# A change to a kernel

A Trainium2 kernel in raw Bass. Each change is traced through the code before it is run; then its result is given, and at the end why.

## The inputs

From the reference program:

~~~python
D_MODEL = 1024
BATCH = 1
SEQ = 512
DEPTH = 2
GLA_HEADS = 4
GLA_DK = 64
GLA_DV = 128
GLA_GATE_RANK = 16
GLA_GATE_TEMP = 16.0
GLA_CHUNK = 64
NSA_HEADS = 8
NSA_KV_GROUPS = 2
NSA_HPG = NSA_HEADS // NSA_KV_GROUPS
NSA_DH = 64
NSA_CMP_BLOCK = 32
NSA_CMP_STRIDE = 16
NSA_CMP_HIDDEN = 128
NSA_SEL_BLOCK = 64
NSA_TOPN = 16
NSA_WINDOW = 512
NSA_QBLOCK = 128
NSA_BRANCHES = 3
SGU_WIDTH = 2 * D_MODEL
SGU_GROUPS = 8
SGU_CHUNK = 128
FFN_HIDDEN = 4 * D_MODEL
NORM_EPS = 1e-6
NEG_BIG = -1e30
POS_BIG = 1e30
EVEN_PROJ_SIZES = (GLA_HEADS * GLA_DK, GLA_HEADS * GLA_DK, GLA_HEADS * GLA_DV, GLA_GATE_RANK, GLA_HEADS * GLA_DV, NSA_HEADS * NSA_DH, NSA_KV_GROUPS * NSA_DH, NSA_KV_GROUPS * NSA_DH, NSA_KV_GROUPS * NSA_DH, NSA_KV_GROUPS * NSA_DH, NSA_KV_GROUPS * NSA_DH, NSA_KV_GROUPS * NSA_DH, NSA_HEADS * NSA_BRANCHES)
EVEN_PROJ_WIDTH = sum(EVEN_PROJ_SIZES)
EVEN_MIX_WIDTH = GLA_HEADS * GLA_DV + NSA_HEADS * NSA_DH
DEPTH_2 = 1
GRID_W = 64
HEAD_DIM = 64
def setup_inputs(seed=0):
    out = dict(first_inputs(seed))
    for name, value in second_inputs(seed + 1).items():
        if name != "x":
            out[name + "_2"] = value
    return out
def setup_inputs(seed=0):
    import zlib
    import numpy as np
    out = dict(_drawn_inputs(seed))
    spreads = {}
    factors = {'nsa_gate_b': 4.689,
     'o_ln_g': 3.8,
     'o_ln_b': 22.564,
     'ln0_b_2': 2.8,
     'b_in_2': 8.0,
     'na_rpb_2': 42.814,
     'swa_sink_2': 64.0,
     'b_out_2': 3.355,
     'ln1_b_2': 2.782,
     'b_ff1_2': 6.871,
     'b_ff2_2': 3.332,
     'ln2_b_2': 2.795}
    for name, (base, spread) in spreads.items():
        noise = np.random.default_rng([zlib.crc32(name.encode()), seed]).standard_normal(out[name].shape)
        drawn = base * np.exp(spread * noise) if base else spread * noise
        out[name] = jnp.asarray(drawn.astype(out[name].dtype))
    for name, factor in factors.items():
        out[name] = (out[name] * factor).astype(out[name].dtype)
    return out
~~~

## The kernel

This version passes the check below. Parts that the changes do not touch are left out, as marked.

~~~python
from contextlib import ExitStack
import numpy as np
import concourse.bass as bass
from concourse import mybir
F32 = mybir.dt.float32
F32R = mybir.dt.float32r
BF16 = mybir.dt.bfloat16
ACT = mybir.ActivationFunctionType
ALU = mybir.AluOpType
AX = mybir.AxisListType
P = 128
T = 512
HT = T // 2
TB = T // P
D = 1024
KC = D // P
# ... lines 17 to 19 left out
NEG = -1e30
HD = 64
GLA_CHUNK = 64
CMP_BLOCK, CMP_STRIDE, N_CMP = 32, 16, 31
CMP_STEP = 8
CMP_STEPS = CMP_BLOCK // CMP_STEP
NA_W, NA_ROWS, NA_KW = 64, 8, 16
PIECE = 8
NA_KEYS = 4 * NA_ROWS * PIECE
NA_TABLES = ((0, 0), (1, 1), (2, 1), (3, 2))
# ... lines 30 to 34 left out
BASE, NP = {}, 0
for _name, _n in STAGES:
    BASE[_name] = NP
    NP += _n
VEC, NV = {}, 0
# ... lines 40 to 48 left out
    CON[_name] = NC
    NC += _n
ITEM, NI = {}, 0
# ... lines 52 to 75 stand in the diff
GAIN = 14
def panel_reader(n):
    for name, first, count in [(s, BASE[s], c) for s, c in STAGES]:
        if first <= n < first + count:
# ... lines 80 to 82 left out
            if name == "sgu_in":
                return "gelu" if i < 16 else "dve"
# ... lines 85 to 87 left out
    raise AssertionError(n)
READS = {"act": [0], "dve": [0]}
for _n in range(NP):
# ... lines 91 to 97 stand in the diff
TAIL_AT = {"ffn0": 4, "sgu_out": 6, "ffn1": 7, "mix2_out": 9, "ffn2": 11}
NSA_FIRST, NSA_THEN = (7, 6, 4, 5), (2, 3, 0, 1)
BANK = []
for _name, _n in STAGES:
    for _j in range(_n):
        if BASE[_name] + _j in BESIDE:
            BANK.append(_j % 2)
        elif _name == "mix0_nsa":
            BANK.append(NSA_THEN[_j])
        elif _name in LED and _j < 4:
# ... lines 108 to 114 left out
        elif _name in TAIL_AT and _j >= _n - 4:
# ... lines 116 to 122 left out
V_BANKS = ((2, 3, 4, 5), (0, 1, 6, 7), (2, 3, 4, 5), (0, 1, 6, 7))
MIX_AT = {4: (0,), 5: (1,), 6: (2, 3), 7: (4,), 8: (5, 6), 9: (7,), 10: (8, 9), 11: (10,), 12: (11,), 13: (12,), 14: (13,),
          15: (14, 15)}
# ... lines 126 to 140 stand in the diff
        def sem(name):
            if name not in sems:
                sems[name] = ctx.enter_context(nc.semaphore(name))
            return sems[name]
# ... lines 145 to 152 left out
        xa = keep("xa", [P, KC, 2, T], F32R)
# ... lines 154 to 164 left out
        part = nc.alloc_sbuf_tensor_at("part", [P, T], F32, offset=misc_at)
        vecs = keep("vecs", [P, NV])
        cons = keep("cons", [P, NC])
        halfb = keep("halfb", [P, 2, P], BF16)
        lowb = keep("lowb", [P, 2, P], BF16)
        upb = keep("upb", [P, 2, P], BF16)
        stat = keep("stat", [P, 16, 16])
# ... lines 172 to 174 left out
        def at(name, shape, kb, dt=F32):
# ... lines 176 to 196 left out
        n_q = at("n_q", [P, 4, T], 16)
        n_c = at("n_c", [P, 2, T], 72)
        n_k = at("n_k", [P, 2, T], 24)
        n_v = at("n_v", [P, 2, TB, P], 28)
# ... lines 201 to 211 left out
        n_gate = at("n_gate", [P, TB, 24], 79.5)
# ... lines 213 to 225 left out
        t2 = at("t2", [P, 4, 3 * NA_KEYS], 16)
        a_vm = at("a_vm", [P, 2, T], 28)
        a_q = at("a_q", [P, 4, T], 32)
        a_k = at("a_k", [P, 4, T], 40)
        a_v = at("a_v", [P, TB, T], 48)
        w_q = at("w_q", [P, 4, T], 56)
        w_k = at("w_k", [P, 1, T], 64)
        w_v = at("w_v", [P, TB, P], 66)
        a_p = at("a_p", [P, 2, 2, T], 68)
        a_pt = at("a_pt", [P, 2, 2, T], 76)
        a_s = xf
        sig = at("sig", [P, 2 * KC, T], 32)
        xs = at("xs", [P, KC, 2, T], 32, F32R)
        ps = [ctx.enter_context(nc.psum_tensor(f"ps{i}", [P, T], F32)) for i in range(8)]
# ... lines 240 to 265 left out
        def pe_free_bank(pe, bank, n, more=0):
# ... lines 267 to 331 left out
        def pe_tail(pe, name, operand, after, inside=lambda s, q, k: None):
# ... lines 333 to 529 left out
        def act_items(act, name, dst, src, n=KC, first=0):
            for k in range(n):
                act_item(act, ITEM[name] + k, dst[:, first + k], src(ITEM[name] + k))
        def pool_items(pool, name, dst, src, n=KC, first=0):
# ... lines 534 to 630 left out
        def pe_var(pe, m, s, squares, blocks=range(KC)):
# ... lines 632 to 664 left out
        def pe_ffn(pe, s, ready, after, squares=None, tail=None, inside=lambda s, q, k: None):
# ... lines 666 to 690 left out
        def act_ffn(act, s, bias=None, r=None, squares=None):
# ... lines 692 to 735 left out
        def dve_ffn(dve, s):
# ... lines 737 to 745 left out
            def gather(g, j):
# ... lines 747 to 749 left out
                if g is first and s != "ffn2":
                    ins = nc.vector.tensor_copy(acc[:, k], src)
                else:
# ... lines 753 to 756 left out
                    ins = nc.vector.tensor_tensor(acc[:, k], acc[:, k], src, ALU.add)
                ins.then_inc(taken["dve"], 1)
            first, last = 0, 3
# ... lines 760 to 782 left out
        rows = (slice(0, HD), slice(HD, P))
        def near_keys(p, t, c):
            pieces = a_k[:, p].rearrange("d (q e x) -> d q e x", q=2, e=4)
            if c == 0:
                return pieces[:, :, t]
            if t in (0, 3):
                return pieces[:, :, 1 if t == 0 else 2]
            first = (t + 1) * 64
            return a_k[:, p, first:first + 256].rearrange("d (q x) -> d q x", q=2)[:, :, 0:64]
        def near_values(t, c):
            if c == 0:
                return a_v[:, t]
            return {0: a_v[:, 1], 1: a_vm[:, 0], 2: a_vm[:, 1], 3: a_v[:, 2]}[t]
        def by_row(tile):
            return tile.rearrange("p (r e c) -> p r e c", r=NA_ROWS, e=8)
# ... lines 798 to 860 stand in the diff
                        mm = nc.tensor.matmul(ps[2][r, t * P:(t + 1) * P], c_vbd[:, g, 3], c_pt[:, g, t], start=False,
                                              stop=t == TB - 1)
            mm.then_inc(sem("at_values"), 1)
        def pe_blocks(pe, first, blocks, operand):
            for b in blocks:
                n, k = first + b // KC, b % KC
                if k == 0:
                    pe_free(pe, n)
                    pe.wait_ge(lo_done, n + 1)
                for w, xx in ((0, 0), (0, 1), (1, 0)):
                    mm = nc.tensor.matmul(ps[BANK[n]][:, :], ring[:, n % RING, w, k * P:(k + 1) * P],
                                          operand[:, k, xx], start=(k == 0 and w == 0 and xx == 0),
                                          stop=(k == KC - 1 and w == 1))
                if k == KC - 1:
                    mm.then_inc(panel_done, 1)
        def pe_attention(pe, first, last, buffers, beside):
            for i in range(first, last + 2):
                if i < last:
                    pe_scores(pe, i)
                beside(i - first)
                if first <= i - 1 < last:
                    pe_turn(pe, i - 1, buffers[0])
                if i - 2 >= first:
                    pe_values(pe, i - 2, buffers[1])
        NMAX, SUM, SINK, DEN, REC, WGT, SINK_IN, MAX_IN = range(8)
        def act_attention(act, first, last, buffers, early, beside, out):
# ... lines 887 to 970 stand in the diff
            for k in range(4):
                i = count + k
# ... lines 973 to 977 left out
        def dve_outs(dve, name, count, scale=None):
            for k in range(4):
                i = ITEM[name] + k
                xf_free(dve, i)
                dve.wait_ge(sem("outs_turned"), count + k + 1)
                bank = ps[4 + (count + k) % 2][:, :]
                if scale is None:
                    ins = nc.vector.tensor_copy(xf[:, i % 4], bank)
                else:
                    ins = nc.vector.scalar_tensor_tensor(out=xf[:, i % 4], in0=bank, scalar=scale(k)[0],
                                                         in1=scale(k)[1], op0=ALU.mult, op1=ALU.mult)
                ins.then_inc(sem("xf_ready"), 1)
# ... lines 990 to 994 left out
        def act_value(act, n, bias=0.0):
# ... lines 996 to 1002 left out
            nc.scalar.activation(dst, values, ACT.Identity, bias=bias).then_inc(taken["act"], 1)
        def value_bank(v):
            return ps[3] if v == 10 else ps[6 + v % 2]
        def pe_value(pe, n):
# ... lines 1007 to 1009 left out
            if v >= 2:
                pe.wait_ge(sem("v_done"), v - 1)
# ... lines 1012 to 1014 left out
        def dve_value(dve, n, dst):
            v = VT[n]
            dve.wait_ge(sem("v_turn"), v + 1)
            nc.vector.tensor_copy(dst, value_bank(v)[:, :].rearrange("p (t d) -> p t d", t=TB))\
                .then_inc(sem("v_done"), 1)
        M0, M2 = BASE["mix0_in"], BASE["mix2_in"]
        block = ctx.enter_context(nc.Block())
# ... lines 1022 to 1049 left out
        def _(pool):
# ... lines 1051 to 1076 left out
                pool.wait_ge(sem("cmp_hidden"), q - 1)
                load_w1(q)
            for s in range(2):
                for q in range(3):
                    for c in range(2):
# ... lines 1082 to 1086 left out
                        nc.gpsimd.tensor_tensor(part[:, half(s)], xf[:, 0, 0:HT] if 2 * q + c == 1 else part[:, half(s)],
                                                xf[:, q, half(c)], ALU.add).then_inc(sem("post_part"), 1)
# ... lines 1089 to 1126 left out
            def load_rpb(hd):
                pool.dma_start(t2[:, hd % 4], rpb[hd]).then_inc(sem(f"pool_in{hd % 4}"), 16)
            for hd in range(4):
                load_rpb(hd)
            for k in range(KC):
                pool_ln_lo(pool, 0, 0, k)
# ... lines 1133 to 1139 stand in the diff
                i = ITEM["mixed"] + c
                pool_item(pool, i, xs[:, c], tile(i))
            def pool_ln(m, name, src, lo):
# ... lines 1143 to 1151 left out
        def _(pe):
# ... lines 1153 to 1156 left out
            pe_panel(pe, M0, xa, (sem("pre_lo"), 0), blocks=range(4), last=False, stop=False, split=False)
            pe_panel(pe, M0, xa, (sem("pre_lo"), 0), blocks=range(4, KC), start=False)
# ... lines 1159 to 1162 left out
            nc.tensor.matmul(ps[7][:, :], mean_w, part[:, :], start=True, stop=True).then_inc(sem("x_summed"), 1)
# ... lines 1164 to 1175 left out
            def gla_score():
                pe.wait_ge(sem("gla_ke"), 4)
                pe.wait_ge(sem("v_done"), 4)
# ... lines 1179 to 1194 left out
            def gla_outputs(first):
# ... lines 1196 to 1199 left out
                for t in (first, first + 1):
                    for odd in range(2):
# ... lines 1202 to 1204 left out
                        for p in range(2):
                            hd = 2 * p + odd
# ... lines 1207 to 1269 left out
            def cmp_hidden(q):
                if q == 0:
                    pe.wait_ge(sem("xf_out"), 4)
                pe.wait_ge(sem("cmp_blocks"), q + 1)
                pe.wait_ge(sem(f"pool_in{q % 2}"), 16 * (q // 2 + 1))
                i, second = divmod(q, 2)
                for j in range(CMP_STEP):
                    mm = nc.tensor.matmul(ps[3][:, i * HD:(i + 1) * HD], c_w1[:, q % 2, j], c_bl[:, q % 2, j],
                                          start=(second == 0 and j == 0), stop=(second == 1 and j == CMP_STEP - 1))
                mm.then_inc(sem("cmp_hidden"), 1)
# ... lines 1280 to 1320 left out
            def beside_nsa(i):
# ... lines 1322 to 1327 left out
                if i == 1:
                    pe_panel(pe, M0 + 22, xa, blocks=range(4), stop=False, last=False)
                    gla_turn_out(2)
                    gla_turn_out(3)
                    pe.wait_ge(sem("v_done"), 6)
                if i == 2:
                    pe_panel(pe, M0 + 22, xa, blocks=range(4, KC), start=False, free=False)
                    pe.wait_ge(sem("xf_out"), 3)
# ... lines 1336 to 1344 stand in the diff
                    if i == SCORE_AT[g]:
                        cmp_score(g)
                    if i == TURN_AT[g]:
                        cmp_turn_probs(g)
                if i in OUT_AT:
                    cmp_output(OUT_AT.index(i))
# ... lines 1351 to 1497 left out
            for i in range(4, 12):
                n = M2 + i
                pe_panel(pe, n, xa)
                if n - 1 in VT:
                    pe_value(pe, n - 1)
            pe_blocks(pe, M2 + 12, range(0, 2), xa)
            pe_value(pe, M2 + 11)
# ... lines 1505 to 1514 stand in the diff
                    if c == 5:
                        pe.wait_ge(sem("rope_out"), 5)
                        pe_value(pe, M2 + 17)
                        continue
                    pe.wait_ge(taken["act"], READS["act"][M2 + 13 + c])
                    if c >= 1:
# ... lines 1521 to 1529 stand in the diff
                pe_panel(pe, G2 + j, xa)
            for c in range(KC):
                n = BASE["mix2_branch"] + c
                pe_panel(pe, n, xb, (sem("o_lo"), 0) if c == 0 else None, blocks=range(4), last=False)
                if c >= 2:
                    pe.wait_ge(sem("branch_taken"), c - 1)
                pe_panel(pe, n, xb, (sem("o_lo"), 0) if c == 0 else None, blocks=range(4, 8), free=False,
# ... lines 1537 to 1559 left out
        def _(act):
# ... lines 1561 to 1564 left out
            nc.scalar.activation(ring[:, 0, 0, 0:T], raw[:, 0, 0:T], ACT.Copy).then_inc(sem("first_hi"), 1)
            act.wait_ge(sem("vecs_in"), 16)
            for k in range(KC):
                act.wait_ge(sem(f"x_in{k}"), 16)
                act_pre(act, 0, k)
                if k == 0:
                    act.wait_ge(landed[0], 16)
                    nc.scalar.activation(ring[:, 0, 0, T:2 * T], raw[:, 0, T:2 * T], ACT.Copy).then_inc(hi_done, 1)
# ... lines 1573 to 1667 left out
                    act.wait_ge(sem("cmp_hidden"), CMP_STEPS)
# ... lines 1669 to 1765 left out
            for i in range(2 * KC):
# ... lines 1767 to 1771 left out
                if i == 1:
                    act.wait_ge(sem("wsum_ready"), 1)
                    for c in range(2):
                        ins = nc.scalar.activation(wsum[:, 4 * c:4 * c + 4].rearrange("p g d -> p (g d)"), ps[4 + c][:, :],
# ... lines 1776 to 1830 left out
            for i in range(12):
# ... lines 1832 to 1835 left out
                if i < 4:
                    quad_out(act, "mix2_in", i)
                    nc.scalar.activation(by_piece(a_q[:, i]), by_row(ps[BANK[n]][:, :]), ACT.Identity,
                                         bias=bqa[:, i:i + 1], scale=HD ** -0.5).then_inc(taken["act"], 1)
                elif i < 8:
                    act.wait_ge(panel_done, n + 1)
                    for q in range(2):
                        dst = a_k[:, i - 4].rearrange("p (q e r c) -> p q r e c", q=2, e=4, r=NA_ROWS)[:, q]
                        keys = ps[BANK[n]][:, :].rearrange("p (r e q c) -> p q r e c", r=NA_ROWS, e=4, q=2)[:, q]
                        ins = nc.scalar.activation(dst, keys, ACT.Identity, bias=b)
                    ins.then_inc(taken["act"], 1)
# ... lines 1847 to 1861 stand in the diff
                    act_value(act, M2 + 17, b)
                    return
                if c >= 2:
                    act.wait_ge(sem("rope_out"), c - 1)
                copy_out(M2 + 12 + c, rtmp[:, c % 2], ACT.Identity, bias=b)
            def take_gate(j):
                copy_out(BASE["mix2_gate"] + j, sig[:, j], ACT.Identity, bias=col("b_in", 18 + KC * (j % 2) + j // 2))
            def sigmoid(j):
                act.wait_ge(taken["act"], READS["act"][BASE["mix2_gate"] + j + 1])
# ... lines 1871 to 1877 stand in the diff
                take_gate(j)
                sigmoid(j - 12)
# ... lines 1880 to 1911 left out
        def _(dve):
# ... lines 1913 to 1915 left out
            nc.vector.tensor_tensor(ring[:, 0, 1, 0:T], raw[:, 0, 0:T], ring[:, 0, 0, 0:T].bitcast(F32),
                                    ALU.subtract).then_inc(sem("first_lo"), 1)
            dve.wait_ge(sem("vecs_in"), 16)
            for k in range(KC):
                dve_pre_lo(dve, 0, k)
                if k == 0:
                    dve.wait_ge(hi_done, 1)
                    nc.vector.tensor_tensor(ring[:, 0, 1, T:2 * T], raw[:, 0, T:2 * T], ring[:, 0, 0, T:2 * T].bitcast(F32),
                                            ALU.subtract).then_inc(lo_done, 1)
# ... lines 1925 to 1928 left out
            nc.vector.tensor_scalar(stat[:, 8, 4:12], vecs[:, VEC["sink"]:VEC["sink"] + 8], -1.0, None, ALU.mult)
# ... lines 1930 to 2048 left out
            def cmp_blocks(q):
                i, second = divmod(q, 2)
                if q == 0:
                    dve.wait_ge(sem("cmp_zero"), 2)
                    dve.wait_ge(sem("tables_in"), 64)
                if second == 0:
                    dve.wait_ge(taken["dve"], READS["dve"][M0 + 22 + i])
                if q >= 2:
                    dve.wait_ge(sem("cmp_hidden"), q - 1)
                src = n_c[:, i].rearrange("p (c s) -> p s c", s=CMP_STRIDE)
                for g in range(2):
                    r = slice(HD * g, HD * g + HD)
                    for odd in range(2):
                        ins = nc.vector.tensor_tensor(c_bl[HD * odd:HD * odd + HD, q % 2, :, 32 * g:32 * g + N_CMP],
                                                      src[r, odd::2, second:second + N_CMP],
                                                      c_pos[r, i, CMP_STRIDE * second + odd:CMP_STRIDE * (second + 1):2]
                                                      .unsqueeze(2).to_broadcast([HD, CMP_STEP, N_CMP]), ALU.add)
                ins.then_inc(sem("cmp_blocks"), 1)
            def cmp_kv_copy():
# ... lines 2068 to 2071 left out
                for j in range(4):
                    r = slice(32 * j, 32 * j + 32)
                    ins = nc.vector.tensor_copy(c_vbd[r, :, j], ps[3][r, P:2 * P].rearrange("p (g d) -> p g d", g=2))
# ... lines 2075 to 2079 left out
            def cmp_mask(u):
                dve.wait_ge(sem("cmp_scores"), u + 1)
                for t in range(2):
                    neg = cons[:, CON["cmpneg"] + 32 * (2 * u + t):CON["cmpneg"] + 32 * (2 * u + t) + 32]
                    for g in range(2):
                        ins = nc.vector.tensor_tensor(c_s[:, g, 2 * u + t],
# ... lines 2086 to 2096 left out
            def cmp_sum(u):
                dve.wait_ge(sem("cmp_exp"), u + 1)
                for t in range(2):
                    one = cons[:, CON["cmpone"] + 32 * (2 * u + t):CON["cmpone"] + 32 * (2 * u + t) + 32]
                    for g in range(2):
                        ins = nc.vector.tensor_tensor(c_e[:, g, 2 * u + t], c_e[:, g, 2 * u + t],
# ... lines 2103 to 2105 left out
            def cmp_weigh(u):
# ... lines 2107 to 2109 left out
                for g in range(2):
                    ins = nc.vector.tensor_tensor(gated[:, 8 * g:8 * g + 8].rearrange("p (t h) -> p t h", t=2),
# ... lines 2112 to 2114 left out
            def cmp_scale(u):
                flat = cmp_flat(c_e, u)
                nc.vector.tensor_tensor(flat, flat, cmp_row(11).unsqueeze(3).to_broadcast([P, 2, 8, 32]),
                                        ALU.mult).then_inc(sem("cmp_probs"), 1)
            def cmp_add(p):
                dve.wait_ge(sem("cmp_out"), p + 1)
                dve.wait_ge(sem("at_out"), p + 1)
                nc.vector.tensor_tensor(xf[:, p], xf[:, p], ps[3][:, :], ALU.add).then_inc(sem("nsa_x"), 1)
# ... lines 2123 to 2147 left out
            def out_heads(i, kind, p):
# ... lines 2149 to 2151 left out
                elif kind == "nsa":
                    dve.wait_ge(sem("xlo_ready"), p + 1)
                    dve.wait_ge(sem("at_values"), i + 1)
                    nc.vector.tensor_copy(xf[:, p], ps[2][:, :]).then_inc(sem("at_out"), 1)
                else:
                    k = p + (4 if kind == "swa" else 0)
                    dve.wait_ge(sem("o_hi"), k + 1)
                    dst, heads, hi = xb[:, k, 1], ps[2][:, :], xb[:, k, 0].bitcast(F32)
                    if kind == "na":
                        dst, heads, hi = by_row(dst), by_piece(heads), by_row(hi)
                    nc.vector.tensor_tensor(dst, heads, hi, ALU.subtract).then_inc(sem("o_lo"), 1)
# ... lines 2163 to 2171 stand in the diff
                    if i == TOP_AT[u]:
                        cmp_top(u)
                    if i == CENTRE_AT[u]:
                        cmp_centre(u)
                    if i == SUM_AT[u]:
                        cmp_sum(u)
                    if i == WEIGH_AT[u]:
# ... lines 2179 to 2182 left out
            def out_nsa(s, q):
# ... lines 2184 to 2189 left out
                nc.vector.tensor_tensor(dst, dst, src, ALU.add).then_inc(taken["dve"] if s else sem("tail_out"), 1)
# ... lines 2191 to 2206 left out
            nc.vector.reciprocal(stat[:, 15, TB:2 * TB], stat[:, 15, 0:TB]).then_inc(sem("v_rs"), 1)
# ... lines 2208 to 2210 left out
            def v_stats(g):
                for t in range(TB):
                    dve.wait_ge(sem("v_gelu"), 4 * g + t + 1)
                    ins = nc.vector.bn_stats(bn[:, t, g], v_tok[:, t, g * T:(g + 1) * T])
# ... lines 2215 to 2231 left out
            def mix_out(k):
                dve.wait_ge(sem("mixed_v"), k + 1)
                dve.wait_ge(sem("bmix"), k + 1)
                bias = bmix[:, k].unsqueeze(1).to_broadcast([P, TB, P])
# ... lines 2236 to 2268 left out
            def out_sgu(s, q):
                if q == 3:
# ... lines 2271 to 2275 left out
                    ins = nc.vector.tensor_copy(acc[:, 6:8, half(s)], src)
# ... lines 2277 to 2318 left out
            def rope_out(c):
# ... lines 2320 to 2326 left out
                nc.vector.tensor_tensor(dst, rtmp2[0][:, :], rtmp2[1][:, :], ALU.add).then_inc(sem("rope_out"), 1)
                dve.wait_ge(sem("rope_out"), c + 1)
            for i in range(4, 12):
                n = M2 + i
                dve_split(dve, n)
                if n - 1 in VT:
# ... lines 2333 to 2345 stand in the diff
                    if c == 0:
                        dve.wait_ge(sem("pool_in2"), 32)
                    if c < 5:
                        rope_out(c)
                    else:
                        dve_value(dve, M2 + 17, w_v[:, :, :])
            def mix_values(i):
                if i in (0, 1):
                    dve.wait_ge(sem("v_done"), 10)
                    nc.vector.tensor_copy(a_vm[0:64, i], a_v[0:64, 2 + i]).then_inc(sem("v_done"), 1)
                    nc.vector.tensor_copy(a_vm[64:P, i], a_v[64:P, i]).then_inc(sem("v_done"), 1)
# ... lines 2357 to 2377 left out
            for k in range(4):
                dve_split(dve, B + k)
                dve.wait_ge(panel_done, B + k + 1)
                nc.vector.tensor_tensor(h[:, k], h[:, k], ps[BANK[B + k]][:, :], ALU.add).then_inc(taken["dve"], 1)
# ... lines 2382 to 2412 left out
def packed(inputs):
# ... lines 2414 to 2420 left out
    def paired(first):
        hd = np.arange(8 * HD).reshape(2, 4, HD).transpose(1, 0, 2).reshape(-1)
# ... lines 2423 to 2428 left out
    def ffn(w1, w2):
        parts = []
# ... lines 2431 to 2441 left out
    branch = panels(np.concatenate([f["w_branch_na_2"][0], f["w_branch_swa_2"][0][paired(0)]], 0))
# ... lines 2443 to 2452 left out
    parts = [f["norm_g"], f["gla_b_gate"], f["gla_norm"], None, f["ln0_g_2"], f["ln0_b_2"], f["ln1_g_2"],
             f["ln1_b_2"], f["ln2_g_2"], f["ln2_b_2"], np.concatenate([b_in[two], b_in[2304:]]), f["b_out_2"],
             f["b_ff1_2"], f["b_ff2_2"], f["o_ln_g"], f["o_ln_b"]]
# ... lines 2456 to 2459 left out
    for hd in range(0, P, HD):
# ... lines 2461 to 2481 left out
    for hd in range(0, P, HD):
# ... lines 2483 to 2517 left out
~~~

## The check

Each version is built for the chip and then run in the instruction-level simulator with its race detector on. The run must end, and the outputs must be finite and agree with the reference within bounds. A version can fail by a data race, a semaphore race, a deadlock, NaN or inf, wrong values, a read of memory that it has not written, or a refusal by the build. The simulator fills memory that was never written with NaN and refuses most reads of bytes that still belong to an earlier tile.

## Change 1, to the kernel above

~~~diff
--- before.py
+++ after.py
@@ -52,24 +52,36 @@
 for _name, _n in [("gla", 4), ("sgu", 16), ("mixed", 8)]:
     ITEM[_name] = NI
     NI += _n
-NSA_ORDER = [("sel", 0), ("win", 3), ("sel", 1), ("win", 2), ("sel", 2), ("win", 1), ("sel", 3), ("win", 0)]
-PAIRS = []
+NSA_GROUP = [[("sel", 0), ("win", 2)], [("sel", 3)], [("sel", 1), ("win", 1)], [("win", 3)], [("sel", 2), ("win", 0)]]
+NA_GROUP = [[0, 1], [2, 3]]
+SWA_GROUP = [[1], [0, 3], [2]]
+def parts(blocks):
+    listed, at = [], 0
+    for branch, t, first, count in blocks:
+        listed.append((branch, t, first, count, at))
+        at += count
+    return listed
+UNITS = []
 for _p in range(4):
-    for _k, _t in NSA_ORDER:
-        PAIRS.append((_k, _p, _t, 0, (_t + 1) * P))
-U_NA = len(PAIRS)
+    for _g in NSA_GROUP:
+        UNITS.append(("nsa", _p, parts([(_k, _t, 0, (_t + 1) * P) for _k, _t in _g])))
+U_NA = len(UNITS)
 for _p in range(4):
-    for _t in range(TB):
-        PAIRS.append(("na", _p, _t, 0, NA_KEYS))
-U_SWA = len(PAIRS)
+    for _g in NA_GROUP:
+        UNITS.append(("na", _p, parts([("na", _t, 0, NA_KEYS) for _t in _g])))
+U_SWA = len(UNITS)
 for _p in range(4):
-    for _t in range(TB):
-        _lo, _hi = max(0, _t - 1) * P, min(TB, _t + 2) * P
-        PAIRS.append(("swa", _p, _t, _lo, _hi - _lo))
-NU = len(PAIRS)
+    for _g in SWA_GROUP:
+        UNITS.append(("swa", _p, parts([("swa", _t, max(0, _t - 1) * P, (min(TB, _t + 2) - max(0, _t - 1)) * P) for _t in _g])))
+NU = len(UNITS)
+PARTS = [0]
+for _kind, _p, _parts in UNITS:
+    PARTS.append(PARTS[-1] + len(_parts))
+def keys_of(i):
+    return sum(part[3] for part in UNITS[i][2])
 LAST_OF = {}
-for _i, _u in enumerate(PAIRS):
-    LAST_OF[("nsa" if _u[0] in ("sel", "win") else _u[0], _u[1])] = _i
+for _i, _u in enumerate(UNITS):
+    LAST_OF[_u[:2]] = _i
 ENDS = {_i: _n for _n, _i in LAST_OF.items()}
 ROOT8 = float(np.sqrt(8e-6))
 ROOT8_LN = float(np.sqrt(8e-5))
@@ -91,7 +103,7 @@
     _r = panel_reader(_n)
     for _e in READS:
         READS[_e].append(READS[_e][-1] + (_r == _e))
-NA_PAIRS = U_SWA - U_NA
+NA_UNITS, SWA_UNITS = U_SWA - U_NA, NU - U_SWA
 BESIDE = set(range(BASE["mix2_in"] + 12, BASE["mix2_branch"]))
 QUAD = (2, 3, 4, 5)
 LED = ("ffn0", "ffn1", "mix2_in", "ffn2")
@@ -126,15 +138,17 @@
 PRE_AT = {"ffn0": KC, "sgu_in": 3 * KC, "ffn1": 5 * KC}
 MEAN_PART = (0, 0, 3)
 def blocks_beside(i, count, units):
+    if units == NA_UNITS:
+        return range(min(7 * i, 3 * i + 24), min(7 * i + 7, 3 * i + 27))
     return range(i * count * KC // units, (i + 1) * count * KC // units)
-CMP_AT = {"blocks": 3, "hidden": 4, "gelu": 11, "kv": 12, "kv_copy": 12}
-SCORE_AT = (13, 19)
-TURN_AT = (21, 26)
-OUT_AT = (27, 28, 29)
-MASK_AT, TOP_AT, CENTRE_AT, SUM_AT, WEIGH_AT, SCALE_AT = ((u, u + 6) for u in range(14, 20))
-BLOCK_AT = [3, 3, 4, 5, 5, 6, 7, 7] + [8 + b for b in range(24)]
+CMP_AT = {"blocks": 2, "hidden": 3, "gelu": 7, "kv": 8, "kv_copy": 8}
+SCORE_AT = (8, 10)
+TURN_AT = (13, 16)
+OUT_AT = (17, 18, 19)
+MASK_AT, TOP_AT, CENTRE_AT, SUM_AT, WEIGH_AT, SCALE_AT = (9, 11), (9, 11), (10, 12), (11, 13), (11, 13), (12, 14)
+BLOCK_AT = [2, 2, 3, 3, 3, 4, 4, 4] + [5 + 15 * b // 24 for b in range(24)]
 POOL_IN = (2, 2, 2, 1)
-NA_END = [next(i for i in range(NA_PAIRS) if KC * c + KC - 1 in blocks_beside(i, 6, NA_PAIRS)) for c in range(6)]
+NA_END = [next(i for i in range(NA_UNITS) if KC * c + KC - 1 in blocks_beside(i, 6, NA_UNITS)) for c in range(6)]
 def build(nc, stream, x, vec, con, rope, cmp_pos, cmp_w1, cmp_w2, gate_w, w_s, b_s, rpb, mask, out, stop=None):
     with ExitStack() as ctx:
         sems = {}
@@ -798,63 +812,68 @@
         def by_piece(tile):
             return tile.rearrange("p (e r c) -> p r e c", e=8, r=NA_ROWS)
         def pe_scores(pe, i):
-            kind, p, t, k0, nk = PAIRS[i]
+            unit, p, subs = UNITS[i]
             if i >= 1:
-                pe.wait_ge(sem("at_max" if PAIRS[i - 1][0] == "na" else "at_probs"), 2 * i)
-            q = {"na": a_q, "swa": w_q}.get(kind, n_q)
-            k = {"sel": n_k[:, 0], "win": n_k[:, 1], "na": a_k[:, p], "swa": w_k[:, 0]}[kind]
-            masks = {}
-            if kind in ("sel", "win"):
-                masks[nk // P - 1] = lowb
-            if kind == "swa":
-                if t > 0:
-                    masks[0] = upb
-                if t < TB - 1:
+                pe.wait_ge(sem("at_max" if UNITS[i - 1][0] == "na" else "at_probs"), 2 * PARTS[i])
+            q = {"na": a_q, "swa": w_q, "nsa": n_q}[unit]
+            for kind, t, k0, nk, at in subs:
+                k = {"sel": n_k[:, 0], "win": n_k[:, 1], "na": a_k[:, p], "swa": w_k[:, 0]}[kind]
+                masks = {}
+                if unit == "nsa":
                     masks[nk // P - 1] = lowb
-            last = nk // P - 1
-            for c in range(nk // P):
-                for g, r in enumerate(rows):
-                    keys = near_keys(p, t, c)[r] if kind == "na" else k[r, k0 + c * P:k0 + (c + 1) * P]
-                    mm = nc.tensor.matmul(ps[4 + g][:, c * P:(c + 1) * P], q[r, p, t * P:(t + 1) * P],
-                                          keys, start=True, stop=c not in masks)
-                    if c == last and c not in masks:
-                        mm.then_inc(sem("at_scores"), 1)
-                for w in range(2 if c in masks else 0):
+                if kind == "swa":
+                    if t > 0:
+                        masks[0] = upb
+                    if t < TB - 1:
+                        masks[nk // P - 1] = lowb
+                for c in range(nk // P):
+                    ends = at + c * P + P == keys_of(i)
+                    block = slice(at + c * P, at + (c + 1) * P)
                     for g, r in enumerate(rows):
-                        mm = nc.tensor.matmul(ps[4 + g][:, c * P:(c + 1) * P], halfb[r, w], masks[c][r, w], start=False,
-                                              stop=w == 1)
-                        if c == last and w == 1:
+                        keys = near_keys(p, t, c)[r] if kind == "na" else k[r, k0 + c * P:k0 + (c + 1) * P]
+                        mm = nc.tensor.matmul(ps[4 + g][:, block], q[r, p, t * P:(t + 1) * P], keys, start=True,
+                                              stop=c not in masks)
+                        if ends and c not in masks:
                             mm.then_inc(sem("at_scores"), 1)
+                    for w in range(2 if c in masks else 0):
+                        for g, r in enumerate(rows):
+                            mm = nc.tensor.matmul(ps[4 + g][:, block], halfb[r, w], masks[c][r, w], start=False,
+                                                  stop=w == 1)
+                            if ends and w == 1:
+                                mm.then_inc(sem("at_scores"), 1)
         def pe_turn(pe, i, probs):
             for g in range(2):
-                pe.wait_ge(sem("at_norm"), 2 * i + g + 1)
+                pe.wait_ge(sem("at_norm"), 2 * PARTS[i] + (g + 1) * len(UNITS[i][2]))
                 if i >= 1:
                     pe.wait_ge(sem("at_turned"), 2 * i - 1 + g)
-                for j in range(PAIRS[i][4] // P):
+                for j in range(keys_of(i) // P):
                     mm = nc.tensor.transpose(ps[6 + g][:, j * P:(j + 1) * P], probs[:, i % 2, g, j * P:(j + 1) * P], ident)
                 mm.then_inc(sem("at_turn"), 1)
         def pe_values(pe, i, turned):
-            kind, p, t, k0, nk = PAIRS[i]
+            unit, p, subs = UNITS[i]
             pe.wait_ge(sem("at_turned"), 2 * i + 2)
-            first = last = True
-            if kind in ("sel", "win"):
-                first, last = i % 8 == 0, i % 8 == 7 and p < 3
-                if i % 8 == 0 and p > 0:
-                    pe.wait_ge(sem("at_out"), p)
-            elif t == 0 and i > U_NA:
-                pe.wait_ge(sem("o_lo"), (i - U_NA) // TB)
-            if kind == "na" and p == 0 and t in (1, 2):
-                pe.wait_ge(sem("v_done"), 10 + 2 * t)
-            for j in range(nk // P):
-                for g, r in enumerate(rows):
-                    if kind in ("sel", "win"):
-                        v = n_v[:, int(kind == "win"), j, r]
-                    elif kind == "na":
-                        v = near_values(t, j)[:, P * p + HD * g:P * p + HD * g + HD]
-                    else:
-                        v = w_v[:, k0 // P + j, r]
-                    mm = nc.tensor.matmul(ps[2][r, t * P:(t + 1) * P], v, turned[:, i % 2, g, j * P:(j + 1) * P],
-                                          start=first and j == 0, stop=last and j == nk // P - 1)
+            opens, closes = LAST_OF.get((unit, p - 1), {"nsa": 0, "na": U_NA, "swa": U_SWA}[unit] - 1) + 1 == i, i in ENDS
+            if opens and unit == "nsa" and p > 0:
+                pe.wait_ge(sem("at_out"), p)
+            if opens and unit != "nsa" and i > U_NA:
+                pe.wait_ge(sem("o_lo"), p + (4 if unit == "swa" else 0))
+            for n, (kind, t, k0, nk, at) in enumerate(subs):
+                if kind == "na" and p == 0 and t in (1, 2):
+                    pe.wait_ge(sem("v_done"), 10 + 2 * t)
+                for j in range(nk // P):
+                    for g, r in enumerate(rows):
+                        if unit == "nsa":
+                            v = n_v[:, int(kind == "win"), j, r]
+                            first = opens and n == 0 and j == 0
+                            last = closes and p < 3 and n == len(subs) - 1 and j == nk // P - 1
+                        else:
+                            first, last = j == 0, j == nk // P - 1
+                            if unit == "na":
+                                v = near_values(t, j)[:, P * p + HD * g:P * p + HD * g + HD]
+                            else:
+                                v = w_v[:, k0 // P + j, r]
+                        mm = nc.tensor.matmul(ps[2][r, t * P:(t + 1) * P], v, turned[:, i % 2, g, at + j * P:at + (j + 1) * P],
+                                              start=first, stop=last)
             if i == U_NA - 1:
                 for t in range(TB):
                     for g, r in enumerate(rows):
@@ -887,84 +906,93 @@
             probs, turned = buffers
             for i in range(first, last + 2):
                 if i < last:
-                    kind, p, t, k0, nk = PAIRS[i]
-                    for g in range(2):
-                        s = 2 * (i % 4) + g
-                        act.wait_ge(sem("at_max"), 2 * i + g + 1)
-                        if i >= 2:
-                            act.wait_ge(sem("at_turn"), 2 * i - 3 + g)
-                        src = a_s[:, g, 0:nk] if kind == "na" else ps[4 + g][:, 0:nk]
-                        nc.scalar.activation(probs[:, i % 2, g, 0:nk], src, ACT.Exp, bias=stat[:, NMAX, s:s + 1],
-                                             accum_out=stat[:, SUM, s:s + 1]).then_inc(sem("at_probs"), 1)
-                    if kind == "swa":
-                        s = 2 * (i % 4)
-                        act.wait_ge(sem("at_sink_in"), i - U_SWA + 1)
-                        nc.scalar.activation(stat[:, SINK, s:s + 2], stat[:, SINK_IN, s:s + 2], ACT.Exp)\
-                            .then_inc(sem("at_sink"), 1)
+                    unit, p, subs = UNITS[i]
+                    for n, (kind, t, k0, nk, at) in enumerate(subs):
+                        for g in range(2):
+                            s = 4 * (i % 4) + 2 * n + g
+                            act.wait_ge(sem("at_max"), 2 * PARTS[i] + 2 * n + g + 1)
+                            if i >= 2 and n == 0:
+                                act.wait_ge(sem("at_turn"), 2 * i - 3 + g)
+                            scores = a_s[:, g, at:at + nk] if unit == "na" else ps[4 + g][:, at:at + nk]
+                            nc.scalar.activation(probs[:, i % 2, g, at:at + nk], scores, ACT.Exp, bias=stat[:, NMAX, s:s + 1],
+                                                 accum_out=stat[:, SUM, s:s + 1]).then_inc(sem("at_probs"), 1)
+                        if unit == "swa":
+                            s = 4 * (i % 4) + 2 * n
+                            act.wait_ge(sem("at_sink_in"), PARTS[i] - PARTS[U_SWA] + n + 1)
+                            nc.scalar.activation(stat[:, SINK, s:s + 2], stat[:, SINK_IN, s:s + 2], ACT.Exp)\
+                                .then_inc(sem("at_sink"), 1)
                 early(i - first)
                 if first <= i - 1 < last:
-                    nk = PAIRS[i - 1][4]
                     for g in range(2):
                         act.wait_ge(sem("at_turn"), 2 * i - 1 + g)
                         if i >= 3:
                             act.wait_ge(sem("at_values"), i - 2)
-                        nc.scalar.activation(turned[:, (i - 1) % 2, g, 0:nk], ps[6 + g][:, 0:nk], ACT.Copy)\
-                            .then_inc(sem("at_turned"), 1)
+                        nc.scalar.activation(turned[:, (i - 1) % 2, g, 0:keys_of(i - 1)], ps[6 + g][:, 0:keys_of(i - 1)],
+                                             ACT.Copy).then_inc(sem("at_turned"), 1)
                 beside(i - first)
                 if i - 2 in ENDS and i - 2 >= first:
                     act.wait_ge(sem("at_values"), i - 1)
                     out(*ENDS[i - 2])
+        def dve_maximum(dve, chain, i, n):
+            unit, p, subs = UNITS[i]
+            kind, t, k0, nk, at = subs[n]
+            s = 4 * (i % 4) + 2 * n
+            for g in range(2):
+                dve.wait_ge(sem("at_scores"), 2 * i + g + 1)
+                scores, top = ps[4 + g][:, at:at + nk], stat[:, NMAX, s + g:s + g + 1]
+                if unit == "na":
+                    hd = 2 * p + g
+                    dve.wait_ge(sem(f"pool_in{hd % 4}"), 16 * (POOL_IN[hd % 4] + hd // 4 + 1))
+                    dve.wait_ge(sem("at_probs"), 2 * PARTS[i - 1] + 2 * n + g + 1 if i > U_NA else 2 * PARTS[i])
+                    c = dict(NA_TABLES)[t] * NA_KEYS
+                    chain(nc.vector.tensor_tensor_reduce(a_s[:, g, at:at + nk], scores, t2[:, hd % 4, c:c + nk], 1.0, NEG,
+                                                         ALU.add, ALU.max, stat[:, MAX_IN, s + g:s + g + 1]))
+                    nc.vector.tensor_scalar(top, stat[:, MAX_IN, s + g:s + g + 1], -1.0, None, ALU.mult)\
+                        .then_inc(sem("at_max"), 1)
+                elif unit == "swa":
+                    red = nc.vector.tensor_reduce(stat[:, MAX_IN, s + g:s + g + 1], scores, AX.X, ALU.max, negate=True)
+                else:
+                    nc.vector.tensor_reduce(top, scores, AX.X, ALU.max, negate=True).then_inc(sem("at_max"), 1)
+            if unit == "swa":
+                chain(red)
+                nc.vector.tensor_tensor(stat[:, NMAX, s:s + 2], stat[:, MAX_IN, s:s + 2],
+                                        stat[:, 8, 4 + p:4 + p + 5:4], ALU.min).then_inc(sem("at_max"), 2)
+                dve.wait_ge(sem("at_max"), 2 * PARTS[i] + 2 * n + 2)
+                nc.vector.tensor_tensor(stat[:, SINK_IN, s:s + 2], stat[:, NMAX, s:s + 2],
+                                        stat[:, 8, 4 + p:4 + p + 5:4], ALU.subtract).then_inc(sem("at_sink_in"), 1)
+        def dve_weights(dve, chain, i, probs):
+            unit, p, subs = UNITS[i]
+            s = 4 * (i % 4)
+            row = slice(s, s + 2 * len(subs))
+            dve.wait_ge(sem("at_probs"), 2 * PARTS[i + 1])
+            total, weight = SUM, REC
+            if unit == "swa":
+                dve.wait_ge(sem("at_sink"), PARTS[i + 1] - PARTS[U_SWA])
+                chain(nc.vector.tensor_tensor(stat[:, DEN, row], stat[:, SUM, row], stat[:, SINK, row], ALU.add))
+                total = DEN
+            chain(nc.vector.reciprocal(stat[:, REC, row], stat[:, total, row]))
+            if unit == "nsa":
+                weight = WGT
+                for n, (kind, t, k0, nk, at) in enumerate(subs):
+                    b = 3 * p + (1 if kind == "sel" else 2)
+                    ins = nc.vector.tensor_tensor(stat[:, WGT, s + 2 * n:s + 2 * n + 2], stat[:, REC, s + 2 * n:s + 2 * n + 2],
+                                                  n_gate[:, t, b:b + 13:12], ALU.mult)
+                chain(ins)
+            for g in range(2):
+                for n, (kind, t, k0, nk, at) in enumerate(subs):
+                    v = probs[:, i % 2, g, at:at + nk]
+                    nc.vector.tensor_scalar(v, v, stat[:, weight, s + 2 * n + g:s + 2 * n + g + 1], None, ALU.mult)\
+                        .then_inc(sem("at_norm"), 1)
         def dve_attention(dve, chain, first, last, buffers, early, beside, out):
-            probs = buffers[0]
             for i in range(first, last + 3):
                 if i < last:
-                    kind, p, t, k0, nk = PAIRS[i]
-                    s = 2 * (i % 4)
-                    for g in range(2):
-                        dve.wait_ge(sem("at_scores"), 2 * i + g + 1)
-                        src, dst = ps[4 + g][:, 0:nk], stat[:, NMAX, s + g:s + g + 1]
-                        if kind == "na":
-                            hd = 2 * p + g
-                            dve.wait_ge(sem(f"pool_in{hd % 4}"), 16 * (POOL_IN[hd % 4] + hd // 4 + 1))
-                            dve.wait_ge(sem("at_probs"), 2 * i - 1 + g)
-                            c = dict(NA_TABLES)[t] * NA_KEYS
-                            chain(nc.vector.tensor_tensor_reduce(a_s[:, g, 0:nk], src, t2[:, (2 * p + g) % 4, c:c + nk], 1.0, NEG,
-                                                                 ALU.add, ALU.max, stat[:, MAX_IN, s + g:s + g + 1]))
-                            nc.vector.tensor_scalar(dst, stat[:, MAX_IN, s + g:s + g + 1], -1.0, None, ALU.mult)\
-                                .then_inc(sem("at_max"), 1)
-                            continue
-                        if kind == "swa":
-                            red = nc.vector.tensor_reduce(stat[:, MAX_IN, s + g:s + g + 1], src, AX.X, ALU.max, negate=True)
-                        else:
-                            nc.vector.tensor_reduce(dst, src, AX.X, ALU.max, negate=True).then_inc(sem("at_max"), 1)
-                    if kind == "swa":
-                        chain(red)
-                        nc.vector.tensor_tensor(stat[:, NMAX, s:s + 2], stat[:, MAX_IN, s:s + 2],
-                                                stat[:, 8, 4 + p:4 + p + 5:4], ALU.min).then_inc(sem("at_max"), 2)
-                        dve.wait_ge(sem("at_max"), 2 * i + 2)
-                        nc.vector.tensor_tensor(stat[:, SINK_IN, s:s + 2], stat[:, NMAX, s:s + 2],
-                                                stat[:, 8, 4 + p:4 + p + 5:4], ALU.subtract).then_inc(sem("at_sink_in"), 1)
+                    for n in range(len(UNITS[i][2])):
+                        dve_maximum(dve, chain, i, n)
                 if i - 3 in ENDS and i - 3 >= first:
                     out(i - 3, *ENDS[i - 3])
                 early(i - first)
                 if i < last:
-                    dve.wait_ge(sem("at_probs"), 2 * i + 2)
-                    w = stat[:, SUM, s:s + 2]
-                    if kind == "swa":
-                        dve.wait_ge(sem("at_sink"), i - U_SWA + 1)
-                        chain(nc.vector.tensor_tensor(stat[:, DEN, s:s + 2], w, stat[:, SINK, s:s + 2], ALU.add))
-                        w = stat[:, DEN, s:s + 2]
-                    chain(nc.vector.reciprocal(stat[:, REC, s:s + 2], w))
-                    row = REC
-                    if kind in ("sel", "win"):
-                        b = 3 * p + (1 if kind == "sel" else 2)
-                        chain(nc.vector.tensor_tensor(stat[:, WGT, s:s + 2], stat[:, REC, s:s + 2],
-                                                      n_gate[:, t, b:b + 13:12], ALU.mult))
-                        row = WGT
-                    for g in range(2):
-                        v = probs[:, i % 2, g, 0:nk]
-                        nc.vector.tensor_scalar(v, v, stat[:, row, s + g:s + g + 1], None, ALU.mult)\
-                            .then_inc(sem("at_norm"), 1)
+                    dve_weights(dve, chain, i, buffers[0])
                 beside(i - first)
         def pe_outs(pe, o, count, wait):
             pe.wait_ge(*wait)
@@ -1133,7 +1161,7 @@
             for k in range(KC):
                 pool_ln_lo(pool, 0, 1, k)
             for p in (2, 3):
-                pool.wait_ge(sem("at_max"), 2 * (U_NA + TB * (p - 2) + TB))
+                pool.wait_ge(sem("at_max"), 2 * PARTS[LAST_OF[("na", p - 2)] + 1])
                 load_rpb(2 * p)
                 load_rpb(2 * p + 1)
             for c in range(KC):
@@ -1336,9 +1364,8 @@
                 for b in range(4 * KC):
                     if BLOCK_AT[b] == i:
                         gla_out_block(b)
-                q, odd = divmod(i - CMP_AT["hidden"], 2)
-                if odd == 0 and 0 <= q < CMP_STEPS:
-                    cmp_hidden(q)
+                if 0 <= i - CMP_AT["hidden"] < CMP_STEPS:
+                    cmp_hidden(i - CMP_AT["hidden"])
                 if i == CMP_AT["kv"]:
                     cmp_kv()
                 for g in range(2):
@@ -1505,10 +1532,10 @@
             pe.wait_ge(sem("v_done"), 10)
             G2 = BASE["mix2_gate"]
             def beside_na(i):
-                if i < NA_PAIRS:
-                    pe_blocks(pe, M2 + 12, [b for b in blocks_beside(i, 6, NA_PAIRS) if b >= 2], xa)
-                elif i < 2 * NA_PAIRS:
-                    pe_blocks(pe, G2, blocks_beside(i - NA_PAIRS, 12, NA_PAIRS), xa)
+                if i < NA_UNITS:
+                    pe_blocks(pe, M2 + 12, [b for b in blocks_beside(i, 6, NA_UNITS) if b >= 2], xa)
+                elif i < NA_UNITS + SWA_UNITS:
+                    pe_blocks(pe, G2, blocks_beside(i - NA_UNITS, 12, SWA_UNITS), xa)
                 for c in range(6):
                     if NA_END[c] + 1 != i:
                         continue
@@ -1521,9 +1548,9 @@
                         pe.wait_ge(sem("rope_out"), c)
                     nc.tensor.matmul(ps[3][:, :], cons[:, CON["rot"]:CON["rot"] + P], rtmp[:, c % 2],
                                      start=True, stop=True).then_inc(sem("rope_turn"), 1)
-                if i == NA_PAIRS - 1:
+                if i == NA_UNITS - 1:
                     pe.wait_ge(sem("rope_out"), 5)
-                if i == NA_PAIRS + 1:
+                if i == NA_UNITS + 1:
                     pe.wait_ge(sem("v_done"), 15)
             pe_attention(pe, U_NA, NU, (a_p, a_pt), beside_na)
             for j in range(12, 16):
@@ -1847,15 +1874,16 @@
                 else:
                     act_value(act, n, b)
             def beside(i, first, count, take):
-                if 0 <= i < NA_PAIRS:
-                    for b in blocks_beside(i, count, NA_PAIRS):
+                units = NA_UNITS if count == 6 else SWA_UNITS
+                if 0 <= i < units:
+                    for b in blocks_beside(i, count, units):
                         if b % KC == 0 and take is None:
                             act_split(act, first + b // KC)
                         if b % KC == KC - 1 and take is not None:
                             take(b // KC)
             def split_na(i):
                 beside(i, M2 + 12, 6, None)
-                beside(i - NA_PAIRS, BASE["mix2_gate"], 12, None)
+                beside(i - NA_UNITS, BASE["mix2_gate"], 12, None)
             def take_swa(c):
                 b = col("b_in", 12 + c)
                 if c == 5:
@@ -1871,7 +1899,7 @@
                 nc.scalar.activation(sig[:, j], sig[:, j], ACT.Sigmoid).then_inc(sem("sig_ready"), 1)
             def beside_na(i):
                 beside(i, M2 + 12, 6, take_swa)
-                beside(i - NA_PAIRS, BASE["mix2_gate"], 12, take_gate)
+                beside(i - NA_UNITS, BASE["mix2_gate"], 12, take_gate)
             act_attention(act, U_NA, NU, (a_p, a_pt), split_na, beside_na, out_heads)
             for j in range(12, 16):
                 act_split(act, BASE["mix2_gate"] + j)
@@ -2163,9 +2191,8 @@
             def blocks_nsa(i):
                 if i < 2:
                     dve_split(dve, M0 + 21 + i)
-                q, odd = divmod(i - CMP_AT["blocks"], 2)
-                if odd == 0 and 0 <= q < CMP_STEPS:
-                    cmp_blocks(q)
+                if 0 <= i - CMP_AT["blocks"] < CMP_STEPS:
+                    cmp_blocks(i - CMP_AT["blocks"])
                 for u in range(2):
                     if i == MASK_AT[u]:
                         cmp_mask(u)
@@ -2333,13 +2360,14 @@
                     dve_value(dve, n - 1, a_v[:, :, (i - 9) * P:(i - 8) * P])
             dve_value(dve, M2 + 11, a_v[:, :, 3 * P:4 * P])
             def beside(i, first, count):
-                if 0 <= i < NA_PAIRS:
-                    for b in blocks_beside(i, count, NA_PAIRS):
+                units = NA_UNITS if count == 6 else SWA_UNITS
+                if 0 <= i < units:
+                    for b in blocks_beside(i, count, units):
                         if b % KC == 0:
                             dve_split(dve, first + b // KC)
             def beside_na(i):
                 beside(i, M2 + 12, 6)
-                beside(i - NA_PAIRS, BASE["mix2_gate"], 12)
+                beside(i - NA_UNITS, BASE["mix2_gate"], 12)
                 for c in range(6):
                     if NA_END[c] + 1 != i:
                         continue
~~~

### Trace

1. Hunks in order.
- UNITS replaces PAIRS, adding PARTS and keys_of, with LAST_OF still keyed by (unit, head pair).
- NA_UNITS and SWA_UNITS replace NA_PAIRS.
- blocks_beside, the CMP/SCORE/TURN/OUT/MASK..SCALE/BLOCK tables and NA_END are retimed.
- pe_scores (ps[4], ps[5]) and pe_values (ps[2]) loop over parts, pe_turn (ps[6], ps[7]) over the unit's keys.
- act_attention, dve_maximum and dve_weights use stat columns `4 * (i % 4) + 2 * n + g`, with at_max, at_probs, at_norm, at_sink and at_sink_in counted by part.
- The pool rpb wait is recounted. cmp_hidden and cmp_blocks run every trip. The beside helpers on PE, ACT and DVE use the new counts.

2. Sizes. NSA groups hold 128+384, 512, 256+256, 512 and 384+128 keys, all 512. NA holds 256+256. SWA holds 384, 256+256 and 384. Every unit fits one 2 KiB bank and the T-wide probs. There are 5, 2 and 3 units per head pair: U_NA=20, U_SWA=28, NU=40. PARTS[20]=32, PARTS[28]=48 and PARTS[40]=64. Each (branch, t) appears once per p. Stat columns reach 4*3+2+1=15, inside 16, in rows 0 to 7. The sinks in row 8 are untouched. Whether left-out code uses columns 8 to 15 of those rows at the same time is not visible.

3. Could several score groups in one bank lose bits? Each block has `start=True`, then its mask matmuls with start=False, before the next block starts. The Trainium skill's PSUM page says a first_mm clears bits and not data, so finished blocks stay. The increment `ends` fires once per g: unit 0 ends on win 2 with c=2, masked, at w==1. SWA [0,3] ends on t=3, c=1, unmasked (masks[0]=upb only), so it fires in the first loop. Two at_scores per unit match `2 * i + g + 1`.

4. Reuse of ps[4] and ps[5]: PE waits `2 * PARTS[i]` on at_max after NA and on at_probs otherwise. i=1 waits 4, matching unit 0's two parts by two heads. i=20 waits at_probs 64. i=28 waits at_max 96. NA's at_max follows the chained reduce that copied PSUM into a_s, so the bank has been read.

5. a_s is single-buffered. For i=21, n=1, g=0, DVE waits at_probs 2*32+2+0+1=67. ACT's order for unit 20 is n outer, g inner, so 67 is exactly the exp of n=1, g=0, whose bytes are replaced. i=20 waits 64. a_s now spans 512 columns of xf[:,0:2] instead of 256. Lines placing rtmp and rtmp2 are left out, so an alias there cannot be judged.

6. Exp waits at_max `2 * PARTS[i] + 2 * n + g + 1`, and DVE increments in that order, SWA by 2 per part. Overwriting probs waits at_turn 2i-3+g at n==0, and n=1 follows in ACT's order. at_norm is raised g outer, n inner, and PE waits `(g + 1) * len`: unit 0 needs 2, then 4. at_turned and at_values remain per unit.

7. Does DVE see its own results? In the NSA WGT loop only the last op is chained. The first part's column is written by the op before it on the same queue, and completion of the last is waited for. SWA's two reduces follow the same form, with the at_max wait before SINK_IN. at_sink waits for all parts, PARTS[i+1]-48.

8. Values. NSA: `opens` is true at i=0, 5, 10 and 15. start=True falls only on n==0, j==0, and other columns find clear bits and overwrite. At i=19 stop stays false until the compressed branch adds to it. NA and SWA finish each t before the next starts. o_lo waits are 1, 2, 3 for NA and 4 to 7 for SWA, the same as previously. DVE's `out` for last unit i stands in trip i+3, after only the scores of that trip, while PE waits for it in values(i+1) of the same trip. No cycle.

9. a_vm: unit 20 needs v_done 12 for t=1 at PE trip 2, and unit 21 needs 14 for t=2 at trip 3. mix_values(0) and (1) supply them if called in trips 0 and 1. The call itself is left out.

10. blocks_beside for NA: 0-6, 7-13, 14-20, 21-27, 28-34, 35-41, 42-44, 45-47. This covers 48 blocks with no gap. NA_END is 1, 2, 3, 4, 5, 7. Rope turns fall at 2, 3, 4, 5, 6 and the value turn at 8. take_swa(2) in ACT trip 3 waits rope_out 1, made in DVE trip 2. PE trip 6 waits rope_out 4 from DVE trip 5. `i == NA_UNITS - 1` (7) waits 5 from DVE trip 6, before SWA's first scores at trip 8. v_done 15 comes from DVE trip 8 and is waited for at PE trip 9, with SWA values at 10. The alternating banks also hold: panel 14 starts in trip 2, after panel 12's take in ACT trip 1.

11. Gates: 96 blocks over 12 units is one panel per trip. sig at 32 KiB overlays a_q, a_k and a_v. take_gate(0) runs in ACT trip 8, after NA's last scores at PE trip 7. sig[:,4] comes in trip 12. sig[:,8], over a_v, comes in trip 16, long after values of the last NA unit at PE trip 9, which ACT has observed through at_values. w_q is overlaid by sig 12 to 15 only after attention.

12. Compressed branch. Could gelu at 7 stall on later hidden steps? CMP_STEPS is 32//8=4, so hidden runs at 3 to 6 and line 1668's wait for 4 is met. Blocks at 2 to 5 precede it. kv, kv_copy and score(0) share trip 8: DVE reaches its copy after weights(8), which needs scores(8) and turn(6), both earlier on PE. Mask, top, centre, sum, weigh and scale run at 9, 9, 10, 11, 11, 12, and the second u at +2. Row 11 is written at 11, read at 12, rewritten at 13. Turns at 13 and 16 follow scale at 12 and 14. Outputs run at 17 to 19, within 20 units.

13. Earlier needs. Unit 0 now reads n_k[:,1] at trip 0, where its first use was trip 1, and the wait before the attention loop is left out. n_v[:,1] is needed at PE trip 2, and `pe.wait_ge(sem("v_done"), 6)` stands in trip 1. cmp_hidden(0) waits xf_out 4 one trip sooner, and cmp_blocks(2) in DVE trip 4 needs the n_c take of M0+22. Their producers are left out, and no printed line contradicts them.

14. Pool: `2 * PARTS[LAST_OF[("na", 0)] + 1]` is 2*PARTS[22]=72, and p=3 gives 80, as previously. at_max follows the chained table read.

15. Weighing: all printed counts close. The riskiest printed access is the rewriting of a_s, closed by `2 * PARTS[i - 1] + 2 * n + g + 1`. Remaining risk lies in left-out lines: n_k[:,1] at trip 0, the wider use of xf, and the retimed compressed steps. The forecast is a pass.

Verdict before the run: it passes the check (chance of passing: 69 in 100).

### Result

The version failed with a data race.

~~~text
PsumBankConflict: PSUM bank conflict (core 0): Activation READ(ps4) and the earlier DVE READ(ps4) both use PSUM bank 4, partitions 0-31, and nothing orders them: the earlier instruction is DVE instruction #138 and engine Activation is only synchronized with DVE instructions through #136.
Prior Instruction I-14330 : DVE TensorReduce wait:S[at_scores]>=1 out=[dt.float32@stat_64_set+2:[[256, 128], [1, 1]]] in=[dt.float32@ps4_set+128:[[512, 128], [1, 384]]] op=AluOpType.max axis=AxisListType.X negate=True  update:S[at_max]++1
Current Instruction I-11352 : ACT Activation wait:S[at_max]>=1 out=[dt.float32@n_p_102_set:[[2048, 128], [1, 128]], dt.float32@stat_64_set+16:[[256, 128], [1, 1]]] in=[dt.float32@ps4_set:[[512, 128], [1, 128]], dt.float32@stat_64_set:[[256, 128], [1, 1]], 1, 0] func=ActivationFunctionType.Exp  update:S[at_probs]++1
~~~

## Trying a fix

The Activation exp reads 128 columns of `ps4` after at_max>=1; the DVE reduce, instruction #138, reads 384 columns from `ps4_set+128` into stat column 2. They are unit 0's sel 0 (n=0, g=0) and win 2 (n=1, g=0). `dve_maximum` runs n outer, g inner, raising at_max to 1, 2, 3, 4, so `2 * PARTS[i] + 2 * n + g + 1` orders the exp only behind the first reduce, through #136; #138 may still read bank 4. The columns are disjoint, but the Trainium skill's PSUM page makes two engines' reads of one bank and quadrant collide. Packing two parts per bank set this off. The exp must wait for the last part's maximum of its g. SWA's [0, 3] unit has the same slip. NA exps read `a_s`, so their wait may stay. Curing it at the wait leaves the DVE order unchanged.

~~~diff
--- before.py
+++ after.py
@@ -911,5 +911,6 @@
                         for g in range(2):
                             s = 4 * (i % 4) + 2 * n + g
-                            act.wait_ge(sem("at_max"), 2 * PARTS[i] + 2 * n + g + 1)
+                            seen = n if unit == "na" else len(subs) - 1
+                            act.wait_ge(sem("at_max"), 2 * PARTS[i] + 2 * seen + g + 1)
                             if i >= 2 and n == 0:
                                 act.wait_ge(sem("at_turn"), 2 * i - 3 + g)
~~~

Unit 0's exps now wait for 3 and 4, behind both reads of their own bank. In SWA the last part's min raises at_max past both counts. No cycle arises, because a unit's maxima in NSA and SWA wait for its scores alone, and all its score matmuls come first. One-part units and NA keep their counts. The fault stopped the run at the first unit, so the retimed compressed steps and left-out waits may still hide another; that is the main risk. Chance of passing: 70 in 100.

The patched version passed the check.

The run confirms that exps held until their unit's last reduce of the same g end the conflict, and that the later units also pass; the patched version was not run on a chip. This cures the fault. Given up is a first part's exp beside the second part's reduce of its bank. The SWA [0, 3] conflict was read from the code; no message shows it, and no run tests that wait by itself. There at_max does not go "past both counts": the last part's min raises it from 2 to 4 above the unit's starting count, past g=0's count of 3 and exactly to g=1's count of 4.

## Why change 1 failed

The wait ordered the bytes, not the bank. The PSUM page states the rule and measured it on trn2: two engines in one bank and quadrant collide even for two reads at disjoint columns, giving status 1004 and mostly wrong data. A chip can show this whenever the accesses overlap in time. Before the change one reduce covered `ps[4 + g][:, 0:nk]`, so ACT's `2 * i + g + 1` followed DVE's only read.

The trace in hindsight. Step 6 is where the check was missing. Its counts hold, but it closed on them alone. That proves the maximum in stat is ready; it was never asked which bank DVE touches next. Step 2 had already put 128+384 keys in one bank, so writing each at_max increment with its bank would have shown DVE returning to ps[4] at increment 3 while ACT enters it at 1.

Step 4 checked bank release only for PE, at unit boundaries, never ACT against DVE inside a unit. Step 15 ranked a_s as the riskiest printed access and placed the remaining risk in left-out lines, though the fault was printed. The patched version changes one printed wait and leaves those lines alone.

To carry over. When a change splits one PSUM read into several parts of the same bank, recheck each semaphore count by bank and quadrant and not by columns: every access of one engine must be ordered against every access of the other there, reads against reads included. Here, where DVE does not wait for ACT between the parts, ACT must wait for the last part's access.
